# A change to a kernel

A Trainium2 kernel in Tile for eight cores. Each change is traced through the code before it is run; then its result is given, and at the end why.

## The inputs

From the reference program:

~~~python
D_MODEL = 1024
BATCH = 1
SEQ = 512
DEPTH = 1
CHUNK = 128
RET_HEADS = 4
RET_DK = 128
RET_DV = 256
RET_QK_W = RET_HEADS * RET_DK
RET_V_W = RET_HEADS * RET_DV
SGU_GROUPS = 4
SGU_W = 1024
SGU_GW = SGU_W // SGU_GROUPS
D_FF = 2816
CONV_W = 3
ROPE_BASE = 10000.0
EPS = 1e-6
IN_SPLITS = (RET_QK_W, RET_QK_W, RET_V_W, RET_V_W, SGU_W, SGU_W, D_MODEL, D_MODEL)
IN_W = sum(IN_SPLITS)
kernel_name = "hybrid_retention_sgu_convffn_block"
_drawn_inputs = setup_float32
def setup_float32(seed: int = 0) -> dict:
    key = jax.random.key(0)
    ks = jax.random.split(key, 20)
    f32 = jnp.float32
    nrm = lambda k, shape, s: jax.random.normal(k, shape, f32) * s
    gamma0 = 1.0 - 2.0 ** (-5.0 - np.arange(RET_HEADS, dtype=np.float32))
    logit0 = jnp.asarray(np.log(gamma0) - np.log1p(-gamma0), f32)
    return {
        "x": nrm(ks[0], (BATCH, SEQ, D_MODEL), 1.0),
        "g_pre_mix": 1.0 + nrm(ks[1], (D_MODEL,), 0.05),
        "w_in": nrm(ks[2], (D_MODEL, IN_W), D_MODEL ** -0.5),
        "ret_decay_logit": logit0[None, :] + nrm(ks[3], (2, RET_HEADS), 0.1),
        "sgu_ln_g": 1.0 + nrm(ks[4], (SGU_W,), 0.05),
        "sgu_ln_b": nrm(ks[5], (SGU_W,), 0.02),
        "w_spatial": nrm(ks[6], (SGU_GROUPS, CHUNK, CHUNK), CHUNK ** -0.5),
        "b_spatial": nrm(ks[7], (SGU_GROUPS, CHUNK), 0.02),
        "w_ret_o": nrm(ks[8], (RET_V_W, D_MODEL), RET_V_W ** -0.5),
        "w_sgu_o": nrm(ks[9], (SGU_W, D_MODEL), SGU_W ** -0.5),
        "w_out": nrm(ks[10], (D_MODEL, D_MODEL), D_MODEL ** -0.5),
        "g_post_mix": 1.0 + nrm(ks[11], (D_MODEL,), 0.05),
        "g_pre_ffn": 1.0 + nrm(ks[12], (D_MODEL,), 0.05),
        "w_up": nrm(ks[13], (D_MODEL, 2 * D_FF), D_MODEL ** -0.5),
        "conv_w": nrm(ks[14], (CONV_W, 2 * D_FF), CONV_W ** -0.5),
        "conv_b": nrm(ks[15], (2 * D_FF,), 0.02),
        "w_down": nrm(ks[16], (D_FF, D_MODEL), D_FF ** -0.5),
        "g_post_ffn": 1.0 + nrm(ks[17], (D_MODEL,), 0.05),
    }
def setup_float32(seed=0):
    import zlib
    import numpy as np
    out = dict(_drawn_inputs(seed))
    spreads = {}
    factors = {'sgu_ln_b': 4.193, 'b_spatial': 4.633, 'conv_b': 3.396}
    for name, (base, spread) in spreads.items():
        noise = np.random.default_rng([zlib.crc32(name.encode()), seed]).standard_normal(out[name].shape)
        drawn = base * np.exp(spread * noise) if base else spread * noise
        out[name] = __import__('jax').numpy.asarray(drawn.astype(out[name].dtype))
    for name, factor in factors.items():
        out[name] = (out[name] * factor).astype(out[name].dtype)
    return out
def setup_inputs():
    return {k: jnp.asarray(v).astype(jnp.bfloat16) for k, v in setup_float32(0).items()}
~~~

## The kernel

This version passes the check below.

~~~python
import math
import numpy as np
import ml_dtypes
import concourse.bass as bass
import concourse.tile as tile
from concourse import mybir
BF = mybir.dt.bfloat16
F32 = mybir.dt.float32
AF = mybir.ActivationFunctionType
OP = mybir.AluOpType
P = 128
S = 512
D = 1024
NCORE = 8
T = S // NCORE
FF = 2816
FFC = FF // NCORE
EPS = 1e-6
ALL8 = ("core_a", "core_b", "hbm")
PAIR = ("core_a", "core_b")
def input_shard_spec():
    return {
        "x": (None, ALL8, None),
        "ret_decay_logit": (None, PAIR),
        "sgu_ln_g": (ALL8,),
        "sgu_ln_b": (ALL8,),
        "w_spatial": (PAIR, None, None),
        "b_spatial": (PAIR, None),
    }
def _rope_tables():
    half = 64
    inv = (1.0 / (10000.0 ** (np.arange(half, dtype=np.float32) / half))).astype(np.float32)
    ang = np.arange(S, dtype=np.float32)[None, :] * inv[:, None]
    cos, sin = np.cos(ang), np.sin(ang)
    c = np.concatenate([cos, cos], 0)
    s = np.concatenate([sin, -sin], 0)
    return np.concatenate([c, s], 1).astype(ml_dtypes.bfloat16)
def kernel(tc: tile.TileContext, ins: dict, outs: list) -> None:
    nc = tc.nc
    out = outs[0]
    x = ins["x"]
    w_in = ins["w_in"]
    V, A, G, PE = nc.vector, nc.scalar, nc.gpsimd, nc.tensor
    ident_d = nc.inline_tensor(np.eye(P, dtype=ml_dtypes.bfloat16), name="ident_const")
    rope_d = nc.inline_tensor(_rope_tables(), name="rope_const")
    pid = nc.partition_id(engines=[mybir.EngineType.SP, mybir.EngineType.Activation])
    head = pid // 2
    with (
        tc.tile_pool(name="w", bufs=1) as wp,
        tc.tile_pool(name="wk", bufs=2) as wk,
        tc.tile_pool(name="ps", bufs=6, space=bass.MemoryType.PSUM) as pp,
        tc.tile_pool(name="pst", bufs=2, space=bass.MemoryType.PSUM) as pt,
    ):
        def after(load, dep):
            tc.add_manual_dep(load.ins, dep.ins.name, mybir.DependencyInfo(mybir.DependencyClass.Sync, mybir.DependencyReason.DATA), reason="load pacing")
        def psum(name):
            return pp.tile([P, 512], F32, name=name, tag="ps")
        KT = [(0, 128), (128, 128), (256, 96)]
        HALF = 4 * T
        def pair(name, shape_src, shape_dst, dt=BF):
            return wp.tile(shape_src, dt, name=name + "_src"), wp.tile(shape_dst, dt, name=name + "_dst")
        eh = [pair(f"eh{i}", [P, HALF], [P, 8, HALF]) for i in range(2)]
        e0 = pair("e0", [P, 8], [P, 8, 8], F32)
        e1a = pair("e1a", [P, 8, T], [P, 8, T])
        e1b = pair("e1b", [P, 8, 2 * T], [P, 8, 2 * T])
        e1g = pair("e1g", [P, 8, 2 * T], [P, 8, 2 * T])
        e3 = [pair(f"e3{i}", [P, HALF], [P, 8, HALF]) for i in range(2)]
        e4 = [pair(f"e4{i}", [n, 8, T], [n, 8, T]) for i, (o, n) in enumerate(KT)]
        e5 = [pair(f"e5{i}", [P, 256], [P, 8, 256]) for i in range(2)]
        every = [*eh, e0, e1a, e1b, e1g, *e3, *e4, *e5]
        ENG = mybir.EngineType
        with tc.collective(
            replica_groups=[list(range(8))],
            shared_outs=[d[:] for _, d in every],
            sems=len(every),
        ) as cc, tc.manual_schedule(engines={ENG.Activation, ENG.SP, ENG.DVE, ENG.PE, ENG.Pool}):
            slot = {id(p[1]): i for i, p in enumerate(every)}
            GATHER, SCATTER = dict(repeat="R p c -> S p R c"), dict(rearrange="R p S c -> S p R c")
            def exchange(p, how):
                sem = cc.sems[slot[id(p[1])]]
                inc = cc.remote_dma_broadcast_einops(p[1][:], p[0][:], remote_sem=sem, **how)
                trig = cc.last_trigger
                cc.wait_inc(sem, inc, acquire=[p[1][:]])
                return trig
            ones = wp.tile([P, P], BF, name="ones")
            V.memset(ones[:], 1.0)
            warm = wp.tile([P, S], BF, name="warm")
            V.memset(warm[:], 0.0)
            eps_t = wp.tile([P, 1], F32, name="eps_t")
            V.memset(eps_t[:], EPS)
            one_t = wp.tile([P, 1], F32, name="one_t")
            V.memset(one_t[:], 1.0)
            on256 = wp.tile([P, P], BF, name="on256")
            V.memset(on256[:], 1.0 / 256)
            mh = wp.tile([P, 4], F32, name="mh")
            V.memset(mh[:], -0.5)
            identf = wp.tile([P, P], F32, name="identf")
            def warm_pe(n):
                pw = psum("pw")
                for _ in range(n):
                    PE.matmul(pw[:], ones[:], warm[:], start=True, stop=True)
            lgt = wp.tile([P, 2], BF, name="lgt")
            ident = wp.tile([P, P], BF, name="ident")
            rows = wp.tile([8, P], BF, name="rows")
            rows2 = wp.tile([24, P], BF, name="rows2")
            rope = wp.tile([P, 2 * S], BF, name="rope")
            wsp = wp.tile([P, P], BF, name="wsp")
            lnrow = wp.tile([2, P], BF, name="lnrow")
            bsp = wp.tile([P, P], BF, name="bsp")
            xown = wp.tile([T, D], BF, name="xown")
            cvrow = wp.tile([4, 2, FFC], BF, name="cvrow")
            dif = wp.tile([P, 896], F32, name="dif")
            A.preload_act_table_set("natural_log_exp_and_others")
            nc.sync.dma_start(xown[:], x[0, :, :])
            wbig = {n: wk.tile([P, 8, D], BF, name=n + "_sb", tag="W", bufs=4) for n in ("w_sgu_o", "w_ret_o", "w_out")}
            wv = {n: ins[n].rearrange("(k p) n -> p k n", p=P) for n in wbig}
            nc.sync.dma_start(rows[:], ins["g_pre_mix"][:].rearrange("(k p) -> k p", p=P))
            nc.sync.dma_start(wbig["w_sgu_o"][:, 0:2, :], wv["w_sgu_o"][:, 0:2, :])
            nc.scalar.dma_start(ident[:], ident_d[:, :])
            nc.scalar.dma_start(lgt[:], ins["ret_decay_logit"].rearrange("t o -> (t o)").partition_broadcast(P))
            G.iota(dif[:], [[1, 896]], base=-384, channel_multiplier=-1, allow_small_or_imprecise_dtypes=True)
            for i, n in enumerate(("g_post_mix", "g_pre_ffn", "g_post_ffn")):
                G.dma_start(rows2[i * 8:(i + 1) * 8, :], ins[n][:].rearrange("(k p) -> k p", p=P))
            loads = []
            def load(o, i, ahead=3, gate=None):
                d = nc.sync.dma_start(o, i)
                if gate is not None:
                    after(d, gate)
                if len(loads) >= ahead:
                    after(d, loads[-ahead])
                loads.append(d)
                return d
            win_v = w_in.rearrange("(k p) n -> p k n", p=P)
            offs = [4096 + pid * P, 1024 + pid * P, 512 + head * P, head * P, 3072 + pid * P, 2048 + pid * P]
            wt = wp.tile([P, 8, 2 * P], BF, name="wt_svv")
            wb = [wp.tile([P, 8, P], BF, name=f"wb{b}") for b in range(2, 6)]
            for b in range(2):
                load(wt[:, :, b * P:(b + 1) * P], win_v[:, :, bass.ds(offs[b], P)], 4)
            def rstd(o, i, scale):
                A.activation(o, i, AF.Ln, bias=eps_t[:], scale=scale)
                A.activation(o, o, AF.Exp, scale=-0.5)
            warm_pe(5)
            gcol = wp.tile([P, 4, 8], F32, name="gcol")
            ssx = wp.tile([T, 2], F32, name="ssx")
            rsx = wp.tile([T, 1], F32, name="rsx")
            sqa = wk.tile([T, D], BF, name="sq", tag="big", bufs=6)
            px = pt.tile([P, 8, T], BF, name="px", tag="pt")
            for k in range(8):
                PE.transpose(px[:, k, :], xown[:, k * P:(k + 1) * P], ident[0:T, 0:T])
            pv = pt.tile([P, 8], BF, name="pv", tag="pt")
            PE.transpose(pv[:], rows[:], ident[0:8, 0:8])
            A.activation(sqa[:, 0:512], xown[:, 0:512], AF.Square, accum_out=ssx[:, 0:1])
            V.tensor_tensor_reduce(sqa[:, 512:D], xown[:, 512:D], xown[:, 512:D], 1.0, 0.0, OP.mult, OP.add, accum_out=ssx[:, 1:2])
            V.tensor_tensor(ssx[:, 0:1], ssx[:, 0:1], ssx[:, 1:2], OP.add)
            A.activation(rsx[:], ssx[:, 0:1], AF.Ln, bias=eps_t[0:T, :], scale=1.0 / D)
            A.activation(rsx[:], rsx[:], AF.Exp, scale=-0.5)
            dec = wp.tile([P, 896], F32, name="dec")
            lz = wp.tile([P, 2], F32, name="lz")
            la = wp.tile([P, 2], F32, name="la")
            lg = wp.tile([P, 2], F32, name="lg")
            nlgb = wp.tile([P, 1], F32, name="nlgb")
            dmid = wp.tile([P, 2, P], F32, name="dmid")
            V.tensor_scalar(lz[:], lgt[:], 0.0, None, OP.min)
            V.scalar_tensor_tensor(la[:], lz[:], 2.0, lgt[:], OP.mult, OP.subtract)
            xs = wk.tile([T, D], BF, name="xs", tag="big", bufs=6)
            V.tensor_scalar(xs[:], xown[:], rsx[:, 0:1], None, OP.mult)
            V.tensor_copy(gcol[:, 0, :], pv[:])
            A.activation(la[:], la[:], AF.Exp)
            A.activation(la[:], la[:], AF.Ln, bias=one_t[:], scale=1.0)
            ph = [pp.tile([P, 4, T], BF, name=f"ph{h}", tag="ps") for h in range(2)]
            for k in range(8):
                PE.transpose(ph[k // 4][:, k % 4, :], xs[:, k * P:(k + 1) * P], ident[0:T, 0:T])
            teh = []
            for h in range(2):
                ks = slice(4 * h, 4 * h + 4)
                V.tensor_tensor(eh[h][0][:].rearrange("p (k t) -> p k t", k=4), ph[h][:], gcol[:, 0, ks].unsqueeze(2).broadcast_to([P, 4, T]), OP.mult)
                teh.append(exchange(eh[h], GATHER))
            G.dma_start(wsp[:], ins["w_spatial"][0, :, :])
            G.dma_start(lnrow[0:1, :], ins["sgu_ln_g"][:].unsqueeze(0))
            G.dma_start(lnrow[1:2, :], ins["sgu_ln_b"][:].unsqueeze(0))
            G.dma_start(bsp[:], ins["b_spatial"][0, :].partition_broadcast(P))
            load(wb[0][:], win_v[:, :, bass.ds(offs[2], P)], 4, gate=teh[0])
            load(wb[1][:], win_v[:, :, bass.ds(offs[3], P)], 4)
            nc.sync.dma_start(rope[:], rope_d[:, :])
            for b in range(4, 6):
                load(wb[b - 2][:], win_v[:, :, bass.ds(offs[b], P)])
            wg = wp.tile([P, 8, 2 * P], BF, name="wgate")
            load(wg[:], win_v[:, :, bass.ds(5120 + pid * 256, 256)])
            for k in range(2, 8):
                load(wbig["w_sgu_o"][:, k, :], wv["w_sgu_o"][:, k, :], 4)
            nc.sync.dma_start(cvrow[0:3, :, :], ins["conv_w"].rearrange("t (h n) -> t h n", h=2)[:, :, bass.ds(pid * FFC, FFC)])
            nc.sync.dma_start(cvrow[3:4, :, :], ins["conv_b"][:].unsqueeze(0).rearrange("t (h n) -> t h n", h=2)[:, :, bass.ds(pid * FFC, FFC)])
            for k in range(8):
                load(wbig["w_ret_o"][:, k, :], wv["w_ret_o"][:, k, :], 4)
            for hh in range(4):
                load(wbig["w_out"][:, :, hh * 256:(hh + 1) * 256], wv["w_out"][:, :, hh * 256:(hh + 1) * 256])
            wup = []
            wup_v = ins["w_up"].rearrange("(k p) (h n) -> h p k n", p=P, h=2)
            for hh in range(2):
                t = wp.tile([P, 8, FFC], BF, name=f"wup{hh}")
                load(t[:], wup_v[hh][:, :, bass.ds(pid * FFC, FFC)])
                wup.append(t)
            pv = pt.tile([P, 24], BF, name="pv6", tag="pt")
            PE.transpose(pv[:], rows2[:], ident[0:24, 0:24])
            warm_pe(5)
            V.tensor_tensor(lg[:], lz[:], la[:], OP.subtract)
            V.tensor_scalar(nlgb[:], lg[:, 1:2], -1.0, None, OP.mult)
            mid = slice(384, 512)
            V.tensor_scalar(dmid[:, 0, :], dif[:, mid], 0.0, nlgb[:, 0:1], OP.min, OP.mult)
            V.tensor_scalar(dmid[:, 1, :], dif[:, mid], 0.0, lg[:, 0:1], OP.max, OP.mult)
            V.tensor_tensor(dmid[:, 0, :], dmid[:, 0, :], dmid[:, 1, :], OP.add)
            A.activation(dec[:, 0:384], dif[:, 0:384], AF.Exp, scale=nlgb[:])
            A.activation(dec[:, 512:896], dif[:, 512:896], AF.Exp, scale=lg[:, 0:1])
            A.activation(dec[:, mid], dmid[:, 0, :], AF.Exp)
            A.preload_act_table_set("gelu_apprx_tanh_and_others")
            V.tensor_copy(gcol[:, 1:4, :], pv[:].rearrange("p (a k) -> p a k", a=3))
            xoT = wp.tile([P, 8, T], F32, name="xoT")
            hv = [eh[h][1][:].rearrange("p r (k t) -> p k r t", k=4) for h in range(2)]
            hT = wk.tile([P, 8, D], BF, name="hT", tag="W", bufs=4)
            for k in range(8):
                V.tensor_copy(hT[:, k, 0:S].rearrange("p (r t) -> p r t", r=8), hv[k // 4][:, k % 4, :, :])
            def proj(w, o=0):
                ps = psum("pj")
                for k in range(8):
                    PE.matmul(ps[:], w[:, k, o:o + P], hv[k // 4][:, k % 4, :, :], start=(k == 0), stop=(k == 7))
                return ps
            gsv = wp.tile([P, 4, P], F32, name="gsv")
            vt = wp.tile([P, 4, P], BF, name="vt")
            pas = [psum(f"pa{i}") for i in range(4)]
            for h in range(2):
                for i in range(4):
                    for k in range(4):
                        PE.matmul(pas[i][:, 0:256], hT[:, 4 * h + k, i * P:(i + 1) * P], wt[:, 4 * h + k, :], start=(h == 0 and k == 0), stop=(h == 1 and k == 3))
            V.tensor_copy(xoT[:], px[:])
            V.tensor_copy(identf[:], ident[:])
            lncol = wp.tile([P, 2], F32, name="lncol")
            wspT = wp.tile([P, P], BF, name="wspT")
            bmap = wp.tile([P, P], F32, name="bmap")
            pv = pt.tile([P, P], BF, name="pv4", tag="pt")
            PE.transpose(pv[:], wsp[:], ident[:])
            V.tensor_copy(wspT[:], pv[:])
            pv = pt.tile([P, 2], BF, name="pv2", tag="pt")
            PE.transpose(pv[:], lnrow[:], ident[0:2, 0:2])
            V.tensor_copy(lncol[:], pv[:])
            bt = lambda ap: ap.unsqueeze(1).broadcast_to([P, 8, T])
            gb = lambda i, n=T: gcol[:, i, :].unsqueeze(2).broadcast_to([P, 8, n])
            sqx = wp.tile([P, 8, T], BF, name="sqx")
            sx = wp.tile([P, T], F32, name="sx")
            xg1 = wp.tile([P, 8, T], F32, name="xg1")
            xog2 = wp.tile([P, 8, T], BF, name="xog2")
            g12 = wp.tile([P, 8], F32, name="g12")
            g11 = wp.tile([P, 8], F32, name="g11")
            g1m = wp.tile([P, 8, P], BF, name="g1m")
            G.tensor_tensor(g12[:], gcol[:, 1, :], gcol[:, 2, :], OP.mult)
            G.tensor_tensor(g11[:], gcol[:, 1, :], gcol[:, 1, :], OP.mult)
            G.tensor_tensor(sqx[:], xoT[:], xoT[:], OP.mult)
            G.tensor_tensor(xg1[:], xoT[:], gb(1), OP.mult)
            G.tensor_tensor(xog2[:], xoT[:], gb(2), OP.mult)
            def colsum(sq, w=None):
                pss = psum("cs")
                for k in range(8):
                    PE.matmul(pss[:, 0:T], ones[:] if w is None else w[:, k, :], sq[:, k, :], start=(k == 0), stop=(k == 7))
                return pss
            for i in range(4):
                A.activation(gsv[:, i, :], pas[i][:, 0:P], AF.Gelu_apprx_tanh, accum_out=e0[0][:, 2 * i:2 * i + 1])
            for i in range(4):
                sq2 = wk.tile([P, P], F32, name="sq2", tag="sq2")
                V.tensor_tensor_reduce(sq2[:], gsv[:, i, :], gsv[:, i, :], 1.0, 0.0, OP.mult, OP.add, accum_out=e0[0][:, 2 * i + 1:2 * i + 2])
            exchange(e0, GATHER)
            for i in range(4):
                V.tensor_copy(vt[:, i, :], pas[i][:, P:256])
            def rotary(ps, name):
                raw = wk.tile([P, S], BF, name="rraw", tag="half", bufs=6)
                A.activation(raw[:], ps[:], AF.Copy)
                tmp = wk.tile([P, S], BF, name="rtmp", tag="half", bufs=6)
                r = wp.tile([P, S], BF, name=name)
                V.tensor_tensor(tmp[0:64, :], raw[64:128, :], rope[64:128, S:], OP.mult)
                V.tensor_tensor(tmp[64:128, :], raw[0:64, :], rope[0:64, S:], OP.mult)
                t2 = wk.tile([P, S], BF, name="rt2", tag="half", bufs=6)
                V.tensor_tensor(t2[:], raw[:], rope[:, 0:S], OP.mult)
                V.tensor_tensor(r[:], t2[:], tmp[:], OP.add)
                return r
            pk = proj(wb[0])
            prw = psum("prw")
            PE.matmul(prw[:, 0:P], ones[:], wspT[:], start=True, stop=True)
            kT = rotary(pk, "kT")
            V.tensor_copy(g1m[:], g11[:].unsqueeze(2).broadcast_to([P, 8, P]))
            V.scalar_tensor_tensor(bmap[:], prw[:, 0:P], lncol[:, 1:2], bsp[:], OP.mult, OP.add)
            qT = rotary(proj(wb[1]), "qT")
            pu = proj(wb[2])
            uT = wp.tile([P, S], F32, name="uT")
            A.activation(uT[:], pu[:], AF.Gelu_apprx_tanh)
            pT = wp.tile([P, 4, S], BF, name="pT")
            svn = wp.tile([P, 4, P], BF, name="svn")
            b3 = e1b[0][:].rearrange("p s (a t) -> p s a t", a=2)
            bg = e1g[0][:].rearrange("p s (a t) -> p s a t", a=2)
            st = lambda ap: ap.rearrange("p (s t) -> p s t", s=8)
            def gate(f):
                pg = proj(wg, f * P)
                th = wk.tile([P, S], BF, name="thg", tag="half", bufs=6)
                A.activation(th[:], pg[:], AF.Tanh, scale=0.5)
                return th
            scores = []
            for j in range(4):
                ps = psum("psc")
                PE.matmul(ps[:], kT[:, j * P:(j + 1) * P], qT[:], start=True, stop=True)
                scores.append(ps)
            def decayed(j):
                V.scalar_tensor_tensor(pT[:, j, :], scores[j][:], 128.0 ** -0.5, dec[:, 384 - P * j:896 - P * j], OP.mult, OP.mult)
            decayed(0)
            decayed(1)
            ssum = wp.tile([P, 8], F32, name="ssum")
            V.tensor_reduce(ssum[:], e0[1][:].rearrange("p r c -> p c r"), mybir.AxisListType.X, OP.add)
            V.tensor_scalar(ssum[:], ssum[:], 1.0 / D, None, OP.mult)
            sv3 = ssum[:].rearrange("p (i c) -> p i c", c=2)
            var = wp.tile([P, 4], F32, name="var")
            V.tensor_tensor(var[:], sv3[:, :, 0], sv3[:, :, 0], OP.mult)
            V.tensor_tensor(var[:], sv3[:, :, 1], var[:], OP.subtract)
            V.tensor_scalar(var[:], var[:], 0.0, EPS, OP.max, OP.add)
            rsv = wp.tile([P, 4], F32, name="rsv")
            G.tensor_tensor(rsv[:], var[:], mh[:], OP.pow)
            decayed(2)
            decayed(3)
            pg = proj(wb[3])
            th = wk.tile([P, S], F32, name="th", tag="big", bufs=6)
            A.activation(th[:], pg[:], AF.Tanh, scale=0.5)
            V.scalar_tensor_tensor(b3[:, :, 1, :], st(th[:]), 1.0, st(pg[:]), OP.add, OP.mult)
            po = psum("po")
            for j in range(4):
                PE.matmul(po[:], vt[:, j, :], pT[:, j, :], start=(j == 0), stop=(j == 3))
            A.activation(b3[:, :, 0, :], st(po[:]), AF.Copy)
            exchange(e1b, SCATTER)
            for i in range(4):
                V.tensor_scalar(svn[:, i, :], gsv[:, i, :], ssum[:, 2 * i:2 * i + 1], rsv[:, i:i + 1], OP.subtract, OP.mult)
            thg = gate(0)
            pm = psum("pm")
            for i in range(4):
                PE.matmul(pm[:, i * P:(i + 1) * P], svn[:, i, :], wspT[:], start=True, stop=True)
            mx = wk.tile([P, 4, P], F32, name="mx", tag="big", bufs=6)
            V.scalar_tensor_tensor(mx[:], pm[:].rearrange("p (n c) -> p n c", n=4), lncol[:, 0:1], bmap[:].unsqueeze(1).broadcast_to([P, 4, P]), OP.mult, OP.add)
            V.tensor_tensor(e1a[0][:], st(mx[:].rearrange("p n c -> p (n c)")), st(uT[:]), OP.mult)
            exchange(e1a, SCATTER)
            V.tensor_scalar(bg[:, :, 0, :], st(thg[:]), 0.5, 0.5, OP.mult, OP.add)
            thg = gate(1)
            a3 = e1b[1][:].rearrange("p r (a t) -> p r a t", a=2)
            osq = wk.tile([P, 8, T], BF, name="osq", tag="half", bufs=6)
            V.tensor_tensor(osq[:], a3[:, :, 0, :], a3[:, :, 0, :], OP.mult)
            V.tensor_scalar(bg[:, :, 1, :], st(thg[:]), 0.5, 0.5, OP.mult, OP.add)
            exchange(e1g, SCATTER)
            psx = colsum(sqx)
            V.tensor_copy(sx[:], psx[:, 0:T])
            gates = e1g[1][:].rearrange("p r (a t) -> p (r a) t", a=2)
            def fmm(ps, w, rhs_of, fs):
                for i, f in enumerate(fs):
                    for k in range(8):
                        PE.matmul(ps[:, i * T:(i + 1) * T], w[:, k, f * P:(f + 1) * P], rhs_of(k), start=(k == 0), stop=(k == 7))
            k3 = lambda ap: ap.rearrange("p (k t) -> p k t", t=T)
            hs = [slice(0, 4), slice(4, 8)]
            o4 = a3.rearrange("p (h j) a t -> p j h a t", j=2)
            q4 = osq[:].rearrange("p (h j) t -> p j h t", j=2)
            ps1, ps2 = psum("ps1"), psum("ps2")
            for j in range(2):
                PE.matmul(ps1[:, 0:256], on256[:], o4[:, j, :, 0, :], start=(j == 0), stop=(j == 1))
            for j in range(2):
                PE.matmul(ps2[:, 0:256], on256[:], q4[:, j, :, :], start=(j == 0), stop=(j == 1))
            ys = psum("ys")
            fmm(ys, wbig["w_sgu_o"], lambda k: e1a[1][:, k, :], range(8))
            musq = wk.tile([P, 256], F32, name="musq", tag="half", bufs=6)
            A.activation(musq[:], ps1[:, 0:256], AF.Square)
            A.preload_act_table_set("natural_log_exp_and_others")
            va = wk.tile([P, 256], F32, name="va", tag="half", bufs=6)
            hb = lambda ap: ap.rearrange("p (h t) -> p h t", t=T).unsqueeze(2).broadcast_to([P, ap.shape[-1] // T, 2, T])
            h4 = lambda ap: ap.rearrange("p (h j) t -> p h j t", j=2)
            zc = wk.tile([P, 8, T], BF, name="zc", tag="half", bufs=6)
            o5 = a3.rearrange("p (h j) a t -> p h j a t", j=2)
            V.scalar_tensor_tensor(va[:], musq[:], -1.0, ps2[:, 0:256], OP.mult, OP.add)
            V.tensor_scalar(va[:], va[:], 0.0, EPS, OP.max, OP.add)
            A.activation(va[:], va[:], AF.Ln)
            A.activation(va[:], va[:], AF.Exp, scale=-0.5)
            V.tensor_tensor(h4(zc[:]), o5[:, :, :, 0, :], hb(ps1[:, 0:256]), OP.subtract)
            V.scalar_tensor_tensor(zc[:], zc[:], 0.5, a3[:, :, 1, :], OP.mult, OP.mult)
            zr = wk.tile([P, 8, T], BF, name="zr", tag="half", bufs=6)
            for i in range(2):
                V.tensor_tensor(h4(zr[:, hs[i], :]), h4(zc[:, hs[i], :]), hb(va[:, i * 128:(i + 1) * 128]), OP.mult)
            def fmm2(pss, w, rhs):
                for kh in range(2):
                    for f in range(8):
                        for k in range(4 * kh, 4 * kh + 4):
                            PE.matmul(pss[f // 4][:, (f % 4) * T:(f % 4 + 1) * T], w[:, k, f * P:(f + 1) * P], rhs[:, k, :], start=(kh == 0 and k == 0 and f % 4 == 0), stop=(kh == 1 and k == 7 and f % 4 == 3))
            ms = wk.tile([P, 8, T], F32, name="ms", tag="ms", bufs=1)
            V.tensor_tensor(ms[:], k3(ys[:]), gates[:, 8:16, :], OP.mult)
            yr = [psum("yra"), psum("yrb")]
            fmm2(yr, wbig["w_ret_o"], zr)
            cvcol = wp.tile([P, 2, 3, 4], F32, name="cvcol")
            pv = pt.tile([P, 2, 3, 4], BF, name="pv3", tag="pt")
            for hh in range(2):
                for m, (o, n) in enumerate(KT):
                    PE.transpose(pv[0:n, hh, m, :], cvrow[:, hh, o:o + n], ident[0:4, 0:4])
            mr = wk.tile([P, 8, T], F32, name="mr", tag="big", bufs=6)
            mg = wk.tile([P, 8, T], BF, name="mg", tag="half", bufs=6)
            for i in range(2):
                V.tensor_tensor(mr[:, hs[i], :], k3(yr[i][:, 0:256]), gates[:, hs[i], :], OP.mult)
                V.tensor_tensor(mg[:, hs[i], :], mr[:, hs[i], :], ms[:, hs[i], :], OP.add)
            to = [psum("toa"), psum("tob")]
            fmm2(to, wbig["w_out"], mg)
            b4 = lambda ap: ap.unsqueeze(1).broadcast_to([P, 4, T])
            gs = lambda ap: ap.unsqueeze(2).broadcast_to([P, 4, T])
            sqt = wk.tile([P, 8, T], BF, name="sqt", tag="half", bufs=6)
            xtg = wk.tile([P, 8, T], BF, name="xtg", tag="half", bufs=6)
            tgg = wk.tile([P, 8, T], BF, name="tgg", tag="half", bufs=6)
            for i in range(2):
                A.activation(sqt[:, hs[i], :], k3(to[i][:, 0:256]), AF.Square)
                V.tensor_tensor(xtg[:, hs[i], :], k3(to[i][:, 0:256]), xg1[:, hs[i], :], OP.mult)
            s1 = colsum(sqt)
            s3 = colsum(sqt, g1m)
            s2 = colsum(xtg)
            warm_pe(16)
            r1 = wk.tile([P, T], F32, name="r1", tag="rr", bufs=4)
            r1b = wk.tile([P, T], BF, name="r1b", tag="rrb")
            rstd(r1[:], s1[:, 0:T], 1.0 / D)
            A.activation(r1b[:], r1[:], AF.Copy)
            for i in range(2):
                V.tensor_tensor(tgg[:, hs[i], :], k3(to[i][:, 0:256]), gs(g12[:, hs[i]]), OP.mult)
            q1 = wk.tile([P, T], F32, name="q1", tag="rr", bufs=4)
            V.tensor_tensor(q1[:], r1[:], s3[:, 0:T], OP.mult)
            V.scalar_tensor_tensor(q1[:], s2[:, 0:T], 2.0, q1[:], OP.mult, OP.add)
            V.tensor_tensor(q1[:], r1[:], q1[:], OP.mult)
            V.tensor_tensor(q1[:], q1[:], sx[:], OP.add)
            r2 = wk.tile([P, T], F32, name="r2", tag="rr", bufs=4)
            rstd(r2[:], q1[:], 1.0 / D)
            A.preload_act_table_set("gelu_apprx_tanh_and_others")
            V.tensor_tensor(tgg[:], tgg[:], bt(r1b[:]), OP.mult)
            V.tensor_tensor(tgg[:], tgg[:], xog2[:], OP.add)
            te3 = []
            for i in range(2):
                V.tensor_tensor(e3[i][0][:].rearrange("p (k t) -> p k t", k=4), tgg[:, hs[i], :], b4(r2[:]), OP.mult)
                te3.append(exchange(e3[i], GATHER))
            x2 = wk.tile([P, 2, 2, 2, T], F32, name="x2", tag="big", bufs=6)
            ibm = lambda i: x2[:, i].rearrange("p m b t -> p b m t")
            mb_ = lambda ap: ap.rearrange("p (b m) t -> p b m t", b=2)
            for i in range(2):
                V.tensor_tensor(ibm(i), mb_(k3(to[i][:, 0:256])), mb_(gs(gcol[:, 1, hs[i]])), OP.mult)
            V.tensor_tensor(x2[:].rearrange("p i m b t -> p (i m b) t"), x2[:].rearrange("p i m b t -> p (i m b) t"), bt(r1[:]), OP.mult)
            for i in range(2):
                V.tensor_tensor(ibm(i), ibm(i), mb_(xoT[:, hs[i], :]), OP.add)
            px2 = psum("px2")
            for i in range(2):
                for m in range(2):
                    PE.transpose(px2[:, (2 * i + m) * P:(2 * i + m + 1) * P], x2[:, i, m, :, :].rearrange("p b t -> p (b t)"), identf[:])
            x2T = wp.tile([P, 2, 2, P], F32, name="x2T")
            V.tensor_copy(x2T[:].rearrange("p i m f -> p (i m f)"), px2[:])
            V.tensor_copy(cvcol[:, :, 0:2, :], pv[:, :, 0:2, :])
            V.tensor_copy(cvcol[0:96, :, 2, :], pv[0:96, :, 2, :])
            wdn_v = ins["w_down"].rearrange("(r q) n -> q r n", r=8)
            wdn = []
            for m, (o, n) in enumerate(KT):
                t = wk.tile([P, 8, D], BF, name=f"wdn{m}", tag="W", bufs=4)
                if m < 2:
                    for r in range(8):
                        load(t[0:n, r, :], wdn_v[o:o + n, r, :], ahead=4, gate=te3[0] if m == 0 and 2 <= r < 5 else None)
                else:
                    for c in range(4):
                        load(t[0:n, :, c * 256:(c + 1) * 256], wdn_v[o:o + n, :, c * 256:(c + 1) * 256], ahead=4)
                wdn.append(t)
            h2 = [e3[i][1][:].rearrange("p r (k t) -> p k r t", k=4) for i in range(2)]
            for m, (o, n) in enumerate(KT):
                ps2 = [psum("pup") for _ in range(2)]
                order = [(hh, kh) for kh in range(2) for hh in range(2)] if m == 0 else [(hh, kh) for hh in range(2) for kh in range(2)]
                for hh, kh in order:
                    for k in range(4):
                        PE.matmul(ps2[hh][0:n, :], wup[hh][:, 4 * kh + k, o:o + n], h2[kh][:, k, :, :], start=(kh == 0 and k == 0), stop=(kh == 1 and k == 3))
                cs = [wk.tile([P, S], F32, name="cvt", tag="big", bufs=6) for _ in range(2)]
                ga = wk.tile([P, S], F32, name="ga", tag="big", bufs=6)
                cw = lambda hh, j: cvcol[0:n, hh, m, j:j + 1]
                for hh in range(2):
                    A.activation(cs[hh][0:n, :], ps2[hh][0:n, :], AF.Identity, bias=cw(hh, 3), scale=cw(hh, 1))
                for hh in range(2):
                    c, ps = cs[hh], ps2[hh]
                    V.scalar_tensor_tensor(c[0:n, 1:S], ps[0:n, 0:S - 1], cw(hh, 0), c[0:n, 1:S], OP.mult, OP.add)
                    V.scalar_tensor_tensor(c[0:n, 0:S - 1], ps[0:n, 1:S], cw(hh, 2), c[0:n, 0:S - 1], OP.mult, OP.add)
                A.activation(ga[0:n, :], cs[0][0:n, :], AF.Gelu_apprx_tanh)
                c = cs[1]
                V.tensor_tensor(e4[m][0][:], st(ga[0:n, :]), st(c[0:n, :]), OP.mult)
                exchange(e4[m], SCATTER)
            A.preload_act_table_set("natural_log_exp_and_others")
            pd = [psum("pda"), psum("pdb")]
            for m, (o, n) in enumerate(KT):
                for f in range(8):
                    for r in range(8):
                        PE.matmul(pd[f // 4][:, (f % 4) * T:(f % 4 + 1) * T], wdn[m][0:n, r, f * P:(f + 1) * P], e4[m][1][:, r, :], start=(m == 0 and r == 0 and f % 4 == 0), stop=(m == 2 and r == 7 and f % 4 == 3))
            sqc = wk.tile([P, 8, T], BF, name="sqc", tag="half", bufs=6)
            tg2 = [wk.tile([P, 2, 2, T], BF, name=f"tg2{i}", tag="tg2") for i in range(2)]
            ptg = [pt.tile([P, 2, P], BF, name=f"ptg{i}", tag="pt") for i in range(2)]
            mb = lambda ap: ap.rearrange("p (b m) t -> p b m t", b=2)
            bm = lambda t: t[:].rearrange("p m b t -> p b m t")
            for i in range(2):
                A.activation(sqc[:, hs[i], :], k3(pd[i][:, 0:256]), AF.Square)
                V.tensor_tensor(bm(tg2[i]), mb(k3(pd[i][:, 0:256])), mb(gs(gcol[:, 3, hs[i]])), OP.mult)
            s4 = psum("s4")
            for b in range(2):
                for k in range(8):
                    PE.matmul(s4[b * T:(b + 1) * T, 0:1], sqc[:, k, :], ones[:, 0:1], start=(k == 0), stop=(k == 7))
            for i in range(2):
                for m in range(2):
                    PE.transpose(ptg[i][:, m, :], tg2[i][:, m, :, :].rearrange("p b t -> p (b t)"), ident[:])
            r3 = wk.tile([P, 1], F32, name="r3", tag="r3")
            rstd(r3[:], s4[:, 0:1], 1.0 / D)
            ov = out[0, :, :].rearrange("(r t) (i b n) -> i b t r n", r=8, i=2, b=2)
            for i in range(2):
                V.scalar_tensor_tensor(e5[i][0][:], ptg[i][:].rearrange("p m f -> p (m f)"), r3[:, 0:1], x2T[:, i, :, :].rearrange("p m f -> p (m f)"), OP.mult, OP.add)
                exchange(e5[i], GATHER)
            for i in range(2):
                nc.sync.dma_start(ov[i, 0], e5[i][1][0:64, :, :])
                nc.scalar.dma_start(ov[i, 1], e5[i][1][64:128, :, :])
~~~

## The check

Each version is built for the chip and then run in the instruction-level simulator with its race detector on. The run must end, and the outputs must be finite and agree with the reference within bounds. A version can fail by a data race, a semaphore race, a deadlock, NaN or inf, wrong values, a read of memory that it has not written, or a refusal by the build. The simulator fills memory that was never written with NaN and refuses most reads of bytes that still belong to an earlier tile. Tile gives a tile its slot at its first write; tiles of one tag take their slots in the order in which the code first writes them, while other ready work may be reordered; a deadlock over slots is found when the kernel is built.

## Change 1, to the kernel above

~~~diff
--- before.py
+++ after.py
@@ -115,7 +115,7 @@
             wbig = {n: wk.tile([P, 8, D], BF, name=n + "_sb", tag="W", bufs=4) for n in ("w_sgu_o", "w_ret_o", "w_out")}
             wv = {n: ins[n].rearrange("(k p) n -> p k n", p=P) for n in wbig}
             nc.sync.dma_start(rows[:], ins["g_pre_mix"][:].rearrange("(k p) -> k p", p=P))
-            nc.sync.dma_start(wbig["w_sgu_o"][:, 0:2, :], wv["w_sgu_o"][:, 0:2, :])
+            nc.sync.dma_start(wbig["w_sgu_o"][:, 0:1, :], wv["w_sgu_o"][:, 0:1, :])
             nc.scalar.dma_start(ident[:], ident_d[:, :])
             nc.scalar.dma_start(lgt[:], ins["ret_decay_logit"].rearrange("t o -> (t o)").partition_broadcast(P))
             G.iota(dif[:], [[1, 896]], base=-384, channel_multiplier=-1, allow_small_or_imprecise_dtypes=True)
@@ -186,14 +186,14 @@
                 load(wb[b - 2][:], win_v[:, :, bass.ds(offs[b], P)])
             wg = wp.tile([P, 8, 2 * P], BF, name="wgate")
             load(wg[:], win_v[:, :, bass.ds(5120 + pid * 256, 256)])
-            for k in range(2, 8):
+            for k in range(1, 8):
                 load(wbig["w_sgu_o"][:, k, :], wv["w_sgu_o"][:, k, :], 4)
             nc.sync.dma_start(cvrow[0:3, :, :], ins["conv_w"].rearrange("t (h n) -> t h n", h=2)[:, :, bass.ds(pid * FFC, FFC)])
             nc.sync.dma_start(cvrow[3:4, :, :], ins["conv_b"][:].unsqueeze(0).rearrange("t (h n) -> t h n", h=2)[:, :, bass.ds(pid * FFC, FFC)])
             for k in range(8):
                 load(wbig["w_ret_o"][:, k, :], wv["w_ret_o"][:, k, :], 4)
-            for hh in range(4):
-                load(wbig["w_out"][:, :, hh * 256:(hh + 1) * 256], wv["w_out"][:, :, hh * 256:(hh + 1) * 256])
+            for k in range(8):
+                load(wbig["w_out"][:, k, :], wv["w_out"][:, k, :], 4)
             wup = []
             wup_v = ins["w_up"].rearrange("(k p) (h n) -> h p k n", p=P, h=2)
             for hh in range(2):
@@ -202,7 +202,7 @@
                 wup.append(t)
             pv = pt.tile([P, 24], BF, name="pv6", tag="pt")
             PE.transpose(pv[:], rows2[:], ident[0:24, 0:24])
-            warm_pe(5)
+            warm_pe(7)
             V.tensor_tensor(lg[:], lz[:], la[:], OP.subtract)
             V.tensor_scalar(nlgb[:], lg[:, 1:2], -1.0, None, OP.mult)
             mid = slice(384, 512)
@@ -382,15 +382,15 @@
             zr = wk.tile([P, 8, T], BF, name="zr", tag="half", bufs=6)
             for i in range(2):
                 V.tensor_tensor(h4(zr[:, hs[i], :]), h4(zc[:, hs[i], :]), hb(va[:, i * 128:(i + 1) * 128]), OP.mult)
-            def fmm2(pss, w, rhs):
-                for kh in range(2):
+            def fmm2(pss, w, rhs, cuts):
+                for lo, hi in zip(cuts, cuts[1:]):
                     for f in range(8):
-                        for k in range(4 * kh, 4 * kh + 4):
-                            PE.matmul(pss[f // 4][:, (f % 4) * T:(f % 4 + 1) * T], w[:, k, f * P:(f + 1) * P], rhs[:, k, :], start=(kh == 0 and k == 0 and f % 4 == 0), stop=(kh == 1 and k == 7 and f % 4 == 3))
+                        for k in range(lo, hi):
+                            PE.matmul(pss[f // 4][:, (f % 4) * T:(f % 4 + 1) * T], w[:, k, f * P:(f + 1) * P], rhs[:, k, :], start=(k == 0 and f % 4 == 0), stop=(k == 7 and f % 4 == 3))
             ms = wk.tile([P, 8, T], F32, name="ms", tag="ms", bufs=1)
             V.tensor_tensor(ms[:], k3(ys[:]), gates[:, 8:16, :], OP.mult)
             yr = [psum("yra"), psum("yrb")]
-            fmm2(yr, wbig["w_ret_o"], zr)
+            fmm2(yr, wbig["w_ret_o"], zr, (0, 4, 8))
             cvcol = wp.tile([P, 2, 3, 4], F32, name="cvcol")
             pv = pt.tile([P, 2, 3, 4], BF, name="pv3", tag="pt")
             for hh in range(2):
@@ -402,7 +402,7 @@
                 V.tensor_tensor(mr[:, hs[i], :], k3(yr[i][:, 0:256]), gates[:, hs[i], :], OP.mult)
                 V.tensor_tensor(mg[:, hs[i], :], mr[:, hs[i], :], ms[:, hs[i], :], OP.add)
             to = [psum("toa"), psum("tob")]
-            fmm2(to, wbig["w_out"], mg)
+            fmm2(to, wbig["w_out"], mg, (0, 4, 6, 7, 8))
             b4 = lambda ap: ap.unsqueeze(1).broadcast_to([P, 4, T])
             gs = lambda ap: ap.unsqueeze(2).broadcast_to([P, 4, T])
             sqt = wk.tile([P, 8, T], BF, name="sqt", tag="half", bufs=6)
@@ -443,12 +443,6 @@
             V.tensor_tensor(x2[:].rearrange("p i m b t -> p (i m b) t"), x2[:].rearrange("p i m b t -> p (i m b) t"), bt(r1[:]), OP.mult)
             for i in range(2):
                 V.tensor_tensor(ibm(i), ibm(i), mb_(xoT[:, hs[i], :]), OP.add)
-            px2 = psum("px2")
-            for i in range(2):
-                for m in range(2):
-                    PE.transpose(px2[:, (2 * i + m) * P:(2 * i + m + 1) * P], x2[:, i, m, :, :].rearrange("p b t -> p (b t)"), identf[:])
-            x2T = wp.tile([P, 2, 2, P], F32, name="x2T")
-            V.tensor_copy(x2T[:].rearrange("p i m f -> p (i m f)"), px2[:])
             V.tensor_copy(cvcol[:, :, 0:2, :], pv[:, :, 0:2, :])
             V.tensor_copy(cvcol[0:96, :, 2, :], pv[0:96, :, 2, :])
             wdn_v = ins["w_down"].rearrange("(r q) n -> q r n", r=8)
@@ -469,6 +463,13 @@
                 for hh, kh in order:
                     for k in range(4):
                         PE.matmul(ps2[hh][0:n, :], wup[hh][:, 4 * kh + k, o:o + n], h2[kh][:, k, :, :], start=(kh == 0 and k == 0), stop=(kh == 1 and k == 3))
+                if m == 0:
+                    px2 = psum("px2")
+                    for i in range(2):
+                        for m in range(2):
+                            PE.transpose(px2[:, (2 * i + m) * P:(2 * i + m + 1) * P], x2[:, i, m, :, :].rearrange("p b t -> p (b t)"), identf[:])
+                    x2T = wp.tile([P, 2, 2, P], F32, name="x2T")
+                    V.tensor_copy(x2T[:].rearrange("p i m f -> p (i m f)"), px2[:])
                 cs = [wk.tile([P, S], F32, name="cvt", tag="big", bufs=6) for _ in range(2)]
                 ga = wk.tile([P, S], F32, name="ga", tag="big", bufs=6)
                 cw = lambda hh, j: cvcol[0:n, hh, m, j:j + 1]
~~~

### Trace

1. Hunks in the diff's order.
 - `w_sgu_o`: the early load shrinks from `0:2` to `0:1`, and the later loop starts at 1. Tag "W", tile 0.
 - `w_out`: four column loads become eight row loads with ahead 4.
 - `warm_pe(5)` becomes `warm_pe(7)`. One "ps" bank.
 - `fmm2` gains `cuts`, and its start and stop conditions lose `kh`. Banks of yra/yrb and toa/tob.
 - The calls pass `(0, 4, 8)` and `(0, 4, 6, 7, 8)`.
 - The px2 transposes and the x2T copy leave their place before the cvcol copies.
 - The same lines appear inside the `for m, (o, n) in enumerate(KT)` loop under `if m == 0:`, with their own `for m in range(2)`.

2. w_sgu_o coverage. The early load writes k = 0. The loop `for k in range(1, 8)` writes k = 1, then for example 4, and last 7. Together they cover all eight k rows that `fmm(ys, ...)` reads. Closed.

3. w_out coverage. k = 0 writes `[:, 0, :]`, k = 4 the fifth row and k = 7 the last, each 1024 columns. `fmm2` reads `w[:, k, f*P:(f+1)*P]` for k and f from 0 to 7, all of it inside. `load` with 4 ties each load to the fourth one before it in `loads`; these edges point only backwards, so no cycle forms.

4. `warm_pe(7)`. Every matmul has start and stop and writes the same "pw" tile from `ones` and `warm`, both set by memsets. Nothing reads pw. Two more PE instructions add no new operand.

5. `fmm2` cuts: could a second start clear a partial sum? The Trainium skill's PSUM page says the first flag clears the written-bits of the whole 2 KiB bank on the quadrants written, and a matmul without it overwrites where the bit is clear and adds where it is set.
 - With `(0,4,6,7,8)`, the first trip has lo = 0. f = 0, k = 0 starts bank toa; f = 1, k = 0 has no start and finds clear bits at columns 64 to 127, so it overwrites. f = 4, k = 0 starts tob.
 - Middle trip (4,6): k = 4 and 5, no start, so it adds.
 - Last trip (7,8): k = 7; f = 3 and f = 7 stop.
 - Each bank gets exactly one start, its first matmul. With `(0,4,8)` the order equals the old one. Closed by `start=(k == 0 and f % 4 == 0)`.

6. Moved px2: do the PSUM slots lock up? Six "ps" banks serve toa, tob, s1, s3, s2 and pw, then pup, pup and px2. toa and tob are last read by the V line that writes `ibm(i)` before the loop. That line depends on no pup matmul. s1, s2 and s3 are read earlier by A and V. px2 thus needs only releases that are already issued on V and A. The V copy to x2T waits on PE's transposes, which follow the m = 0 pup matmuls; those wait on e3, whose sends were issued earlier. No cycle is found.

7. Moved px2: does tag "big" lock up because x2 lives longer? The order is sqa, xs, th, mx, mr, x2, then cvt, cvt, ga per trip. x2 is sixth, so its slot can be taken again by the twelfth, the m = 2 `ga`, at the earliest in ring order. The transposes reading x2 come in trip 0, before it. Closed.

8. Operands of px2. Input `x2` is F32, `identf` is F32, the output is F32 in one bank, 4 x 128 columns = 2 KiB. These are the same operands as before; identf is written by V well before. Legal.

9. Names in the new place: does `for m in range(2)` disturb the outer loop? Both loops run in the body of `kernel`, in one Python scope. Trip 0 enters with m = 0, o = 0, n = 128. After the inner loops m = 1. The `enumerate` restores m only at the next trip, so the rest of trip 0 runs with m = 1.
 - `cw = lambda hh, j: cvcol[0:n, hh, m, j:j+1]` is called with m = 1: chunk 0 is convolved with chunk 1's taps and bias. That gives finite wrong numbers.
 - `V.tensor_tensor(e4[m][0][:], ...)` writes `e4[1][0]`, shape [128, 8, 64], which fits since n = 128 for both. No shape refusal follows.
 - `exchange(e4[m], SCATTER)` sends `e4[1]`.
 Trip 1 has m = 1 and writes and sends `e4[1]` again. Trip 2 sends `e4[2]`.

10. Who writes `e4[0]`? `e4[0][0]` is written only by the line in step 9 and `e4[0][1]` only by its exchange. Neither now runs with m = 0 in any trip, on any core. No send elsewhere targets that tile; `shared_outs` only lists it. Yet the down projection's first matmuls read it: m = 0, f = 0, r = 0 takes `e4[m][1][:, r, :]` = `e4[0][1][:, 0, :]`, and so on to f = 7, r = 7. All 64 matmuls read 128 partitions x 64 columns never written. No wait stands before them for this tile, as `wait_inc` for slot e4[0] is never issued. The read happens on every schedule, in a region the simulator fills with NaN.

11. The double use of `e4[1]`'s semaphore. `sem = cc.sems[slot[...]]` is the same for trips 0 and 1, and each trip does `wait_inc(sem, inc)`. A core that passed its own first wait may send its second increments to a peer still missing another core's first, so the first wait could be met by mixed increments. Its second data also lands on the same peer rows as its first, with no printed acknowledgement. This is possible, depends on timing, and depends on ordering inside the collective helper that is not printed.

12. Weighing. The weight loads, `fmm2` and the slots hold. The shadowed `m` leaves `e4[0][1]` without a writer, and PE reads it at the start of the pd group unconditionally. The semaphore and overwrite hazards of step 11 are possible only, and the wrong taps would show only at the final comparison. The forecast is a refused read of memory never written, with a semaphore race as the nearest alternative.

Verdict before the run: it reads memory that it has not written, or goes out of bounds (chance of passing: 2 in 100).

### Result

The version read memory that it had not written, or went out of bounds.

~~~text
concourse.bass_interp.WorkerFailure: Worker process crashed during simulation: 1 (exit code 1), 2 (exit code 1), 3 (exit code 1), 4 (exit code 1), 5 (exit code 1), 6 (exit code 1), 7 (exit code 1), 8 (exit code 1)
Worker 1 raised RuntimeError: Attempt to read data for sbuf tensor e40_dst_127 (id: 22) accessed memory that's uninitialized
(The other workers' errors are in this exception's `raised`, and on stderr.)
~~~

## Trying a fix

Step 9 found the shadowed m and step 10 its result. The message's `e40_dst_127` begins with the name `e40_dst`, the destination of `e4[0]`. The inner `for m in range(2)` leaves m at 1 in trip 0, so `e4[0][1]` gets no exchange. The inner index needs another name.

~~~diff
--- before.py
+++ after.py
@@ -467,6 +467,6 @@
                     px2 = psum("px2")
                     for i in range(2):
-                        for m in range(2):
-                            PE.transpose(px2[:, (2 * i + m) * P:(2 * i + m + 1) * P], x2[:, i, m, :, :].rearrange("p b t -> p (b t)"), identf[:])
+                        for mm in range(2):
+                            PE.transpose(px2[:, (2 * i + mm) * P:(2 * i + mm + 1) * P], x2[:, i, mm, :, :].rearrange("p b t -> p (b t)"), identf[:])
                     x2T = wp.tile([P, 2, 2, P], F32, name="x2T")
                     V.tensor_copy(x2T[:].rearrange("p i m f -> p (i m f)"), px2[:])
~~~

With `mm` inside, m stays 0 through trip 0: the taps, `e4[0][0]` and its exchange are chunk 0's again, and each e4 pair is sent once. No tile or count is added. px2 comes after two pup tiles, and the last reads of toa, tob, s1, s3 and s2 all stand before it. The remaining risk is a fault in the moved lines or the weight loads that the crash hid; none is found. Chance of passing: 91 in 100.

The patched version passed the check.

The run confirms that giving the inner index the name `mm` lets the whole change pass; the patched version was not run on a chip. No hunk was tested alone, so none is proven alone. The patch cures the fault, adds no order and gives up no part of the change. Renaming the outer `m` through the whole trip would also do, with more lines touched.

## Why change 1 failed

A Python `for` loop opens no scope, so an inner loop over an outer loop's name rebinds it for the rest of that trip. The rule comes from the code and the message. Before the change the transposes stood ahead of the `KT` loop, whose `enumerate` set m afresh for every trip. A chip would be harmed: the code shows no writer for that tile, so the matmuls would sum whatever bytes lie there.

The trace in hindsight. The forecast was right. Steps 9 and 10 decided it.

Step 7 is false: "the twelfth, the m = 2 `ga`". With sqa, xs, th, mx, mr, x2 as one to six, trip 0 takes 7 to 9 and trip 1 takes 10 to 12, so the twelfth is trip 1's `ga`. The transposes still come earlier, in trip 0.

The double use of `e4[1]` was not reported; whether it would be is not run. The patched version lacks it, since each `e4[m]` is exchanged once.

The patched version passes in the simulator with the weight loads, `fmm2` cuts and moved px2 together.

To carry over. When a block with its own loop is moved into another loop, check whether the inner loop variable reuses the outer one, and trace every later use of that name in the same trip, including lambdas, through to which tiles are then left without a writer.
